# A change to a kernel

A Trainium2 kernel in Tile. Each change is traced through the code before it is run; then its result is given, and at the end why.

## The inputs

From the reference program:

~~~python
D_MODEL = 2048
BATCH = 1
SEQ = 512
DEPTH = 1
HEAD_DIM = 128
A_Q_HEADS = 8
A_KV_HEADS = 2
A_GROUP = A_Q_HEADS // A_KV_HEADS
WINDOW = 128
A_BLOCK = 128
B_HEADS = 8
GRID_W = 64
WIN_H = 8
WIN_W = 16
Q_COL_BLOCK = 16
K_COL_SPAN = Q_COL_BLOCK + WIN_W
D_FF = 5632
CONV_W = 3
ROPE_THETA = 10000.0
EPS = 1e-6
NEG = -1e30
A_Q_DIM = A_Q_HEADS * HEAD_DIM
A_KV_DIM = A_KV_HEADS * HEAD_DIM
B_DIM = B_HEADS * HEAD_DIM
IN_SPLITS = [A_Q_DIM, A_KV_DIM, A_KV_DIM, B_DIM, B_DIM, B_DIM, D_MODEL, D_MODEL]
IN_COLS = sum(IN_SPLITS)
kernel_name = "hybrid_window_gqa_natten_convglu"
_drawn_inputs = setup_inputs
def setup_inputs(seed: int = 0) -> dict:
    key = jax.random.key(seed)
    ks = jax.random.split(key, 20)
    f32 = jnp.float32
    def nrm(k, shape, scale):
        return jax.random.normal(k, shape, f32) * scale
    L = DEPTH
    return {
        "x": jax.random.normal(ks[0], (BATCH, SEQ, D_MODEL), f32),
        "norm_mix": 1.0 + nrm(ks[1], (L, D_MODEL), 0.02),
        "w_in": nrm(ks[2], (L, D_MODEL, IN_COLS), D_MODEL ** -0.5),
        "a_q_norm": 1.0 + nrm(ks[3], (L, HEAD_DIM), 0.02),
        "a_k_norm": 1.0 + nrm(ks[4], (L, HEAD_DIM), 0.02),
        "a_sink": nrm(ks[5], (L, A_Q_HEADS), 0.5),
        "b_q_norm": 1.0 + nrm(ks[6], (L, HEAD_DIM), 0.02),
        "b_k_norm": 1.0 + nrm(ks[7], (L, HEAD_DIM), 0.02),
        "b_rpb": nrm(ks[8], (L, B_HEADS, 2 * WIN_H - 1, 2 * WIN_W - 1), 0.1),
        "w_branch_a": nrm(ks[9], (L, A_Q_DIM, D_MODEL), A_Q_DIM ** -0.5),
        "w_branch_b": nrm(ks[10], (L, B_DIM, D_MODEL), B_DIM ** -0.5),
        "w_out": nrm(ks[11], (L, D_MODEL, D_MODEL), D_MODEL ** -0.5),
        "norm_ffn": 1.0 + nrm(ks[12], (L, D_MODEL), 0.02),
        "w_up": nrm(ks[13], (L, D_MODEL, 2 * D_FF), D_MODEL ** -0.5),
        "conv_w": nrm(ks[14], (L, CONV_W, 2 * D_FF), CONV_W ** -0.5),
        "conv_b": nrm(ks[15], (L, 2 * D_FF), 0.01),
        "w_down": nrm(ks[16], (L, D_FF, D_MODEL), D_FF ** -0.5),
    }
def setup_inputs(seed=0):
    import zlib
    import numpy as np
    out = dict(_drawn_inputs(seed))
    spreads = {}
    factors = {'norm_mix': 8.0,
     'a_q_norm': 8.0,
     'a_k_norm': 8.0,
     'a_sink': 8.0,
     'b_q_norm': 8.0,
     'b_k_norm': 8.0,
     'b_rpb': 6.726,
     'norm_ffn': 3.904,
     'conv_b': 7.769}
    for name, (base, spread) in spreads.items():
        noise = np.random.default_rng([zlib.crc32(name.encode()), seed]).standard_normal(out[name].shape)
        drawn = base * np.exp(spread * noise) if base else spread * noise
        out[name] = __import__('jax').numpy.asarray(drawn.astype(out[name].dtype))
    for name, factor in factors.items():
        out[name] = (out[name] * factor).astype(out[name].dtype)
    return out
~~~

## The kernel

This version passes the check below.

~~~python
import math
from collections import deque
from contextlib import ExitStack
from functools import partial
import concourse.bass as bass
import concourse.tile as tile
from concourse import mybir
from concourse.masks import make_identity
from concourse._compat import with_exitstack
F32 = mybir.dt.float32
F32R = mybir.dt.float32r
AF = mybir.ActivationFunctionType
ALU = mybir.AluOpType
AX = mybir.AxisListType
PSUM = bass.MemoryType.PSUM
P = 128
D = 2048
S = 512
NT = S // P
KD = D // P
D_FF = 5632
HD = 128
EPS = 1e-6
ISQ = 1.0 / math.sqrt(HD)
SMALLS = (("gffn", 16), ("gqb", 1), ("gkb", 1), ("sink", 8), ("gqa", 128), ("gka", 128),
          ("cos", 256), ("sin", 256), ("mask_a", 384), ("mask_b", 112),
          ("conv_w", 264), ("conv_b", 88))
N_SLOTS, N_P = 62, 6
C_QA, C_KVA, C_QB, C_KB, C_VB, C_GA, C_GB = 0, 1024, 1536, 2560, 3584, 4608, 6656
@with_exitstack
def trunk_kernel(
    ctx: ExitStack,
    tc: tile.TileContext,
    x, x_t, w_in, w_branch_a, w_branch_b, w_out, w_up, w_down,
    norm_mix, small_in, bias_b,
    out,
):
    nc = tc.nc
    pool = lambda name, bufs, **kw: ctx.enter_context(tc.tile_pool(name=name, bufs=bufs, **kw))
    const = pool("const", 1)
    wst = pool("wst", 3)
    big = pool("big", 1)
    tmp = pool("tmp", 1)
    small = pool("small", 4)
    att_ctx = ExitStack()
    attp = lambda name, bufs, **kw: att_ctx.enter_context(tc.tile_pool(name=name, bufs=bufs, **kw))
    att = attp("att", 1)
    banks = {
        "mm": attp("pmm", 4, space=PSUM),
        "at": attp("pat", 3, space=PSUM),
        "tr": attp("ptr", 1, space=PSUM),
    }
    def slot(dt=F32):
        return big.tile([P, S], dt, tag="s", name="s", bufs=N_SLOTS)
    def scratch():
        return tmp.tile([P, S], F32, tag="t", name="t", bufs=4)
    def bank(tag):
        return banks[tag].tile([P, S], F32, tag=tag, name=tag)
    def mm(o, l, r, start, stop):
        nc.tensor.matmul(o, l, r, start=start, stop=stop, skip_group_check=True)
    gmix = const.tile([P, KD], F32, tag="gmix", name="gmix")
    nc.sync.dma_start(gmix, norm_mix)
    ident = const.tile([P, P], F32, tag="ident", name="ident")
    make_identity(nc, ident)
    mhalf = const.tile([P, 16], F32, tag="mhalf", name="mhalf")
    nc.gpsimd.memset(mhalf, -0.5)
    ones = const.tile([P, P], F32, tag="ones", name="ones")
    nc.gpsimd.memset(ones, 1.0)
    nsink = const.tile([P, 8], F32, tag="nsink", name="nsink")
    smalls = const.tile([P, small_in.shape[1]], F32, tag="smalls", name="smalls")
    part, at = {}, 0
    for name, width in SMALLS:
        part[name] = smalls[:, at:at + width]
        at += width
    gffn, gqb, gkb, mb = part["gffn"], part["gqb"], part["gkb"], part["mask_b"]
    gqa, gka, sink_s, ma, cb = part["gqa"], part["gka"], part["sink"], part["mask_a"], part["conv_b"]
    cw = part["conv_w"].rearrange("p (f w) -> p f w", w=3)
    cos_s = part["cos"].rearrange("p (t f) -> p t f", t=NT)
    sin_s = part["sin"].rearrange("p (t f) -> p t f", t=NT)
    def load_smalls():
        nc.sync.dma_start(smalls, small_in)
        nc.vector.tensor_scalar(nsink, sink_s, -1.0, None, op0=ALU.mult)
    steps, stream, queue = [], [], deque()
    def step(layout, w, cols, acts, evac, k0=0, nk=KD, before=None, pre=None, post=None, rate=2):
        width = sum(n for _, n in cols)
        kpb = 1024 // width
        steps.append((layout, kpb, width, nk, acts, evac, before, pre, post, rate))
        for k in range(0, nk, kpb):
            stream.append((w, k0 + k, kpb, cols))
    staged = deque()
    def stage():
        if not stream:
            return
        w, k, kpb, cols = stream.pop(0)
        raw = wst.tile([P, 1024], F32, tag="raw", name="raw", bufs=3)
        hi = wst.tile([P, 1024], F32R, tag="hi", name="hi", bufs=2)
        lo = wst.tile([P, 1024], F32R, tag="lo", name="lo", bufs=2)
        view, at = raw.rearrange("p (a n) -> p a n", a=kpb), 0
        for c, n in cols:
            nc.sync.dma_start(
                view[:, :, at:at + n],
                w[k * P:(k + kpb) * P, c:c + n].rearrange("(a p) n -> p a n", p=P))
            at += n
        nc.scalar.copy(hi, raw)
        nc.vector.tensor_tensor(lo, raw, hi.bitcast(F32), ALU.subtract)
        staged.append((hi.rearrange("p (a n) -> p a n", a=kpb),
                       lo.rearrange("p (a n) -> p a n", a=kpb)))
    def run_queued(n):
        for _ in range(min(n, len(queue))):
            queue.popleft()()
    def run_step(layout, kpb, width, nk, acts, evac, before, pre, post, rate):
        if pre:
            pre()
        outs = width // P if layout == "f" else NT
        ps = [bank("mm") for _ in range(outs)]
        for kb in range(nk // kpb):
            if before:
                before(kb)
            if not staged:
                stage()
            hi, lo = staged.popleft()
            stage()
            run_queued(rate)
            for o in range(outs):
                for a in range(kpb):
                    k = kb * kpb + a
                    ah, al = acts[k]
                    c = slice(o * P, (o + 1) * P)
                    if layout == "f":
                        lh, ll, rh, rl = hi[:, a, c], lo[:, a, c], ah, al
                    else:
                        lh, ll, rh, rl = ah[:, c], al[:, c], hi[:, a], lo[:, a]
                    dst = ps[o] if layout == "f" else ps[o][:, :width]
                    mm(dst, lh, rh, k == 0, False)
                    mm(dst, lh, rl, False, False)
                    mm(dst, ll, rh, False, k == nk - 1)
        for o in range(outs):
            evac(o, ps[o])
        if post:
            post()
    def split(src, alloc=slot, g=None):
        hi, lo = alloc(F32R), alloc(F32R)
        if g is None:
            nc.scalar.copy(hi, src)
            nc.vector.tensor_tensor(lo, src, hi.bitcast(F32), ALU.subtract)
        else:
            nc.scalar.activation(hi, src, AF.Copy, scale=g)
            nc.vector.scalar_tensor_tensor(
                lo, src, g, hi.bitcast(F32), op0=ALU.mult, op1=ALU.subtract)
        return hi, lo
    def rs_from(ss, n, count):
        nc.vector.tensor_scalar(ss, ss, 1.0 / count, EPS, op0=ALU.mult, op1=ALU.add)
        nc.gpsimd.tensor_tensor(ss, ss, mhalf[:, :n], ALU.pow)
    def square_sum(sums, t, n, src):
        nc.scalar.activation(scratch(), src, AF.Square, accum_out=sums[:, t, n:n + 1])
    def row_factor(name, sums):
        rs = const.tile([P, NT], F32, tag="rs" + name, name="rs")
        nc.vector.tensor_reduce(rs, sums, AX.X, ALU.add)
        rs_from(rs, NT, D)
        b = bank("tr" if "tr" in banks else "mm")
        for t in range(NT):
            dg = scratch()[:, :P]
            nc.vector.tensor_scalar(dg, ident, rs[:, t:t + 1], None, op0=ALU.mult)
            nc.tensor.matmul(b[:, t * P:(t + 1) * P], ones, dg, start=True, stop=True)
        row = const.tile([P, S], F32, tag="row" + name, name="row")
        nc.scalar.copy(row, b)
        return rs, row
    hT, h2T, rows = [], [], {}
    sums_m = const.tile([P, NT, 4], F32, tag="sums", name="sums")
    sums_f = const.tile([P, NT, 4], F32, tag="sums2", name="sums")
    def load_hT(kb):
        for k in range(4 * kb, 4 * kb + 4):
            xt = slot()
            nc.sync.dma_start(xt, x_t[k * P:(k + 1) * P])
            hT.append(split(xt, g=gmix[:, k:k + 1]))
    def load_rows(kb):
        for i in range(3 * kb, min(3 * kb + 3, 16)):
            n, t = i // NT, i % NT
            xs = slot()
            nc.sync.dma_start(xs, x[t * P:(t + 1) * P, n * 512:(n + 1) * 512])
            square_sum(sums_m, t, n, xs)
        if kb == 0:
            load_smalls()
        if kb == 6:
            rows["rs"], rows["m"] = row_factor("m", sums_m)
    def head_square(ps, nh, t, sums):
        raw = att.tile([P, 4, HD], F32, tag="qr", name="qr", bufs=6)
        nc.scalar.activation(raw[:, :nh], ps[:, :nh * HD].rearrange("p (h d) -> p h d", d=HD),
                             AF.Copy, scale=rows["rs"][:, t:t + 1])
        sq = scratch().rearrange("p (h d) -> p h d", d=HD)
        nc.scalar.activation(sq[:, :nh], raw[:, :nh], AF.Square)
        rs = sums[:, t, :nh]
        nc.vector.tensor_reduce(rs, sq[:, :nh], AX.X, ALU.add)
        rs_from(rs, nh, HD)
        return raw
    def head_norm(raw, nh, t, sums):
        nc.vector.tensor_tensor(
            raw[:, :nh], raw[:, :nh],
            sums[:, t, :nh].unsqueeze(2).to_broadcast([P, nh, HD]), ALU.mult)
    def rotary(raw, nh, g, t):
        nc.vector.tensor_tensor(
            raw[:, :nh], raw[:, :nh], g.unsqueeze(1).to_broadcast([P, nh, HD]), ALU.mult)
        r4 = raw.rearrange("p h (two f) -> p h two f", two=2)[:, :nh]
        a = scratch().rearrange("p (h two f) -> p h two f", two=2, f=HD // 2)[:, :nh]
        b = scratch().rearrange("p (h two f) -> p h two f", two=2, f=HD // 2)[:, :nh]
        cs = cos_s[:, t].unsqueeze(1).unsqueeze(1).to_broadcast([P, nh, 2, HD // 2])
        sn = sin_s[:, t].unsqueeze(1).unsqueeze(1).to_broadcast([P, nh, 2, HD // 2])
        nc.vector.tensor_tensor(a, r4, cs, ALU.mult)
        nc.vector.tensor_tensor(b, r4, sn, ALU.mult)
        nc.vector.tensor_tensor(r4[:, :, 0], a[:, :, 0], b[:, :, 1], ALU.subtract)
        nc.vector.tensor_tensor(r4[:, :, 1], a[:, :, 1], b[:, :, 0], ALU.add)
    def heads_T(tiles, h, g=None, grid=False):
        b = bank("tr")
        bv = b.rearrange("p (j r c) -> p r j c", j=4, r=8)
        for t in range(NT):
            o = bv[:, 2 * t:2 * t + 2] if grid else b[:, t * P:(t + 1) * P]
            nc.tensor.transpose(o, tiles[t][:, h], ident)
        return split(b, g=g)
    def row_heads(cols, nh, rotate, finish, on_evac=None, then=(), **kw):
        tiles, sums, res = [None] * NT, small.tile([P, NT, 4], F32, tag="rq", name="rq", bufs=3), [None] * nh
        def evac(t, ps):
            if on_evac:
                on_evac(t, ps)
            tiles[t] = head_square(ps, nh, t, sums)
        def rows_of(t):
            head_norm(tiles[t], nh, t, sums)
            if rotate is not None:
                rotary(tiles[t], nh, rotate, t)
        def head(h):
            res[h] = finish(tiles, h)
        def post():
            queue.extend(partial(rows_of, t) for t in range(NT))
            queue.extend(partial(head, h) for h in range(nh))
            queue.extend(then)
        step("t", w_in, cols, hT, evac, post=post, **kw)
        return res
    def v_b(pair, late, **kw):
        raws, res = [], [None] * 2
        def evac(m, ps):
            v = slot()
            nc.scalar.copy(
                v.rearrange("p (j r c) -> p j r c", j=4, r=8),
                ps.rearrange("p (r j c) -> p j r c", j=4, r=8))
            raws.append(v)
        def head(h):
            v = raws[h].rearrange("p (j r c) -> p j r c", j=4, r=8)
            nc.vector.tensor_tensor(
                v, v, rows["m"].rearrange("p (r j c) -> p j r c", j=4, r=8), ALU.mult)
            b = bank("tr")
            for j in range(4):
                nc.tensor.transpose(
                    b[:, j * P:(j + 1) * P], raws[h][:, j * P:(j + 1) * P], ident)
            res[h] = split(b)
        heads = [partial(head, h) for h in range(2)]
        step("f", w_in, [(C_VB + pair * 256, 256)], hT, evac,
             post=None if late else lambda: queue.extend(heads), **kw)
        return res, heads
    def kq_b(pair, v):
        def finish(tiles, h):
            return heads_T(tiles, h, gqb if h < 2 else gkb, grid=True)
        def run(i):
            h = pair * 2 + i
            out_b[h] = attention_b(h, res[i], res[2 + i], v[i])
        res = row_heads(
            [(C_QB + pair * 256, 256), (C_KB + pair * 256, 256)], 4, None, finish,
            then=[partial(run, 0), partial(run, 1)])
    def kv_a(**kw):
        vh, vl = [], []
        def evac_v(t, ps):
            if t % 2 == 0:
                vh.append(slot(F32R))
                vl.append(slot(F32R))
            half = slice((t % 2) * 256, (t % 2) * 256 + 256)
            rs = rows["rs"][:, t:t + 1]
            nc.scalar.activation(vh[-1][:, half], ps[:, 256:], AF.Copy, scale=rs)
            nc.vector.scalar_tensor_tensor(
                vl[-1][:, half], ps[:, 256:], rs, vh[-1][:, half].bitcast(F32),
                op0=ALU.mult, op1=ALU.subtract)
        k = row_heads([(C_KVA, 512)], 2, gka, heads_T, on_evac=evac_v, **kw)
        return k, (vh, vl)
    def q_a(half, k, v):
        def run(i):
            h = half * 4 + i
            out_a[h] = attention_a(h, res[i], k, v)
        res = row_heads([(C_QA + half * 512, 512)], 4, gqa, heads_T,
                        then=[partial(run, i) for i in range(4)])
    def attention(q, k, v_at, add_bias, sink_h=None, grid=False):
        nm = small.tile([P, 4], F32, tag="nm", name="nm")
        sm = small.tile([P, 4], F32, tag="sm", name="sm")
        pr, spans = [], []
        for j in range(4):
            k0, k1 = max(0, j - 1), min(4, j + 2)
            n = (k1 - k0) * P
            b = bank("at")
            qh, ql = q[0][:, j * P:(j + 1) * P], q[1][:, j * P:(j + 1) * P]
            kh, kl = k[0][:, k0 * P:k1 * P], k[1][:, k0 * P:k1 * P]
            mm(b[:, :n], qh, kh, True, False)
            mm(b[:, :n], qh, kl, False, False)
            mm(b[:, :n], ql, kh, False, True)
            s = att.tile([P, 384], F32, tag="p", name="p", bufs=N_P)
            add_bias(j, k0, n, b[:, :n], s[:, :n])
            nc.vector.tensor_reduce(nm[:, j:j + 1], s[:, :n], AX.X, ALU.max, negate=True)
            pr.append(s)
            spans.append((k0, k1, n))
        if sink_h is not None:
            nc.vector.tensor_scalar(nm, nm, nsink[:, sink_h:sink_h + 1], None, op0=ALU.min)
        for j in range(4):
            n = spans[j][2]
            nc.scalar.activation(
                pr[j][:, :n], pr[j][:, :n], AF.Exp, bias=nm[:, j:j + 1], accum_out=sm[:, j:j + 1])
        if sink_h is not None:
            es = small.tile([P, 4], F32, tag="es", name="es")
            nc.scalar.activation(es, nm, AF.Exp, bias=sink_s[:, sink_h:sink_h + 1])
            nc.vector.tensor_tensor(sm, sm, es, ALU.add)
        rc = small.tile([P, 4], F32, tag="rc", name="rc")
        nc.vector.reciprocal(rc, sm)
        for j in range(4):
            n = spans[j][2]
            nc.scalar.activation(pr[j][:, :n], pr[j][:, :n], AF.Copy, scale=rc[:, j:j + 1])
        acc = bank("at")
        for kt in range(4):
            j0, j1 = max(0, kt - 1), min(4, kt + 2)
            n = (j1 - j0) * P
            b = bank("at")
            for j in range(j0, j1):
                off = (kt - spans[j][0]) * P
                nc.tensor.transpose(
                    b[:, (j - j0) * P:(j - j0 + 1) * P], pr[j][:, off:off + P], ident)
            ph = att.tile([P, 384], F32R, tag="ph", name="ph", bufs=2)
            pl = att.tile([P, 384], F32R, tag="pl", name="pl", bufs=2)
            nc.scalar.copy(ph[:, :n], b[:, :n])
            nc.vector.tensor_tensor(pl[:, :n], b[:, :n], ph[:, :n].bitcast(F32), ALU.subtract)
            vh, vl = v_at(kt)
            o = acc[:, j0 * P:j1 * P]
            mm(o, vh, ph[:, :n], kt == 0, False)
            mm(o, vh, pl[:, :n], False, False)
            mm(o, vl, ph[:, :n], False, kt == 3)
        res = slot()
        if grid:
            nc.scalar.copy(
                res.rearrange("p (r j c) -> p j r c", j=4, r=8),
                acc.rearrange("p (j r c) -> p j r c", j=4, r=8))
        else:
            nc.scalar.copy(res, acc)
        return res
    def attention_b(h, q, k, v):
        bias = att.tile([P, 384], F32, tag="bias", name="bias", bufs=2)
        nc.sync.dma_start(bias, bias_b[:, h * 384:(h + 1) * 384])
        def add_bias(j, k0, n, ps, s):
            off = (k0 - j + 1) * P
            m0, nt = ((0, 2), (32, 3), (32, 3), (80, 2))[j]
            nc.vector.scalar_tensor_tensor(
                s, ps, ISQ, bias[:, off:off + n], op0=ALU.mult, op1=ALU.add)
            s4 = s.rearrange("p (i r c) -> p i r c", i=nt, c=16)
            msk = mb[:, m0:m0 + nt * 16].rearrange("p (i c) -> p i c", c=16)
            nc.vector.tensor_tensor(
                s4, s4, msk.unsqueeze(2).to_broadcast([P, nt, 8, 16]), ALU.add)
        return attention(q, k, lambda kt: (v[0][:, kt * P:(kt + 1) * P], v[1][:, kt * P:(kt + 1) * P]),
                         add_bias, grid=True)
    def attention_a(h, q, k, v):
        g = h // 4
        def add_bias(j, k0, n, ps, s):
            off = (k0 - j + 1) * P
            nc.vector.scalar_tensor_tensor(
                s, ps, ISQ, ma[:, off:off + n], op0=ALU.mult, op1=ALU.add)
        def v_at(kt):
            c = (kt % 2) * 256 + g * P
            return v[0][kt // 2][:, c:c + P], v[1][kt // 2][:, c:c + P]
        return attention(q, k[g], v_at, add_bias, sink_h=h)
    out_a, out_b = [None] * 8, [None] * 8
    v_next, late = v_b(0, True, before=load_hT)
    ka, va = kv_a(before=load_rows, then=late)
    q_a(0, ka, va)
    q_a(1, ka, va)
    for pair in range(4):
        kq_b(pair, v_next)
        if pair < 3:
            v_next, _ = v_b(pair + 1, False)
    post = {}
    def end_attention():
        run_queued(len(queue))
        att_ctx.close()
        post["pool"] = pool("post", 1)
        banks.clear()
        banks["mm"] = pool("pmm2", 8, space=PSUM)
    def extra(dt=F32):
        return post["pool"].tile([P, S], dt, tag="e", name="e", bufs=14)
    sga, sgb, merged, oa, ob = {}, {}, [None] * KD, [], []
    def gates(c0, store, base, alloc, **kw):
        def evac(m, ps):
            s = alloc()
            nc.vector.tensor_tensor(s, ps, rows["m"], ALU.mult)
            store[base + m] = s
        step("f", w_in, [(c0 + base * P, 512)], hT, evac, **kw)
    def branch(w, m0, acts, evac, **kw):
        step("f", w, [(m0 * P, 512)], acts, lambda m, ps: evac(m0 + m, ps), nk=8, **kw)
    def evac_a(m, ps):
        s = sga[m]
        nc.scalar.activation(s, s, AF.Sigmoid)
        nc.vector.tensor_tensor(s, ps, s, ALU.mult)
    def evac_b(m, ps):
        s, r = sgb[m], sga[m]
        nc.scalar.activation(s, s, AF.Sigmoid)
        nc.vector.tensor_tensor(s, ps, s, ALU.mult)
        nc.vector.tensor_tensor(r, r, s, ALU.add)
        merged[m] = split(r)
    for blk in range(2):
        gates(C_GA, sga, blk * 4, slot)
    for blk in range(2, 4):
        gates(C_GA, sga, blk * 4, extra, pre=end_attention if blk == 2 else None)
    split_a = lambda: oa.extend(
        split(o, extra if h < 3 else slot) for h, o in enumerate(out_a))
    for blk in range(4):
        branch(w_branch_a, blk * 4, oa, evac_a, pre=split_a if blk == 0 else None)
    for blk in range(4):
        gates(C_GB, sgb, blk * 4, extra if blk == 3 else slot)
    split_b = lambda: ob.extend(split(o) for o in out_b)
    for blk in range(4):
        branch(w_branch_b, blk * 4, ob, evac_b, pre=split_b if blk == 0 else None)
    x2 = [[None] * 4 for _ in range(NT)]
    def project_out(n):
        def pre():
            for t in range(NT):
                x2[t][n] = slot()
                nc.sync.dma_start(x2[t][n], x[t * P:(t + 1) * P, n * 512:(n + 1) * 512])
        def evac(t, ps):
            nc.vector.tensor_tensor(x2[t][n], ps, x2[t][n], ALU.add)
            square_sum(sums_f, t, n, x2[t][n])
        def post():
            for k in range(4 * n, 4 * n + 4):
                b = bank("mm")
                for t in range(NT):
                    nc.tensor.transpose(
                        b[:, t * P:(t + 1) * P], x2[t][n][:, (k % 4) * P:(k % 4 + 1) * P], ident)
                h2T.append(split(b, g=gffn[:, k:k + 1]))
        step("t", w_out, [(n * 512, 512)], merged, evac, pre=pre, post=post)
    for n in range(4):
        project_out(n)
    def conv(idx, ps):
        o, u = slot(), scratch()
        nc.vector.tensor_tensor(u, ps, rows["f"], ALU.mult)
        nc.scalar.activation(o, u, AF.Identity, bias=cb[:, idx:idx + 1], scale=cw[:, idx, 1:2])
        nc.vector.scalar_tensor_tensor(
            o[:, 1:], u[:, :S - 1], cw[:, idx, 0:1], o[:, 1:], op0=ALU.mult, op1=ALU.add)
        nc.vector.scalar_tensor_tensor(
            o[:, :S - 1], u[:, 1:], cw[:, idx, 2:3], o[:, :S - 1], op0=ALU.mult, op1=ALU.add)
        return o
    def up(c):
        tg, acts = [], []
        def evac_gate(m, ps):
            g = conv(c * 4 + m, ps)
            sg = scratch()
            nc.scalar.activation(sg, g, AF.Sigmoid)
            nc.vector.tensor_tensor(g, g, sg, ALU.mult)
            tg.append(g)
        def evac_val(m, ps):
            v = conv(44 + c * 4 + m, ps)
            nc.vector.tensor_tensor(v, tg[m], v, ALU.mult)
            acts.append(split(v))
        def before(kb):
            if c == 0 and kb == 5:
                rows["f"] = row_factor("f", sums_f)[1]
        step("f", w_up, [(c * 512, 512)], h2T, evac_gate, before=before)
        step("f", w_up, [(D_FF + c * 512, 512)], h2T, evac_val)
        return acts
    def down(c, acts, last):
        for n in range(4):
            def evac(t, ps, n=n):
                nc.vector.tensor_tensor(x2[t][n], ps, x2[t][n], ALU.add)
                if last:
                    nc.sync.dma_start(
                        out[t * P:(t + 1) * P, n * 512:(n + 1) * 512], x2[t][n])
            step("t", w_down, [(n * 512, 512)], acts, evac, k0=c * 4, nk=4)
    chunks = D_FF // 512
    prev = up(0)
    for c in range(1, chunks):
        cur = up(c)
        down(c - 1, prev, False)
        prev = cur
    down(chunks - 1, prev, True)
    for st in steps:
        run_step(*st)
def kernel(**inputs):
    import numpy as np
    import concourse.bacc as bacc
    from concourse.bass_utils import run_bass_kernel_spmd
    a = {k: np.asarray(v) for k, v in inputs.items()}
    f = np.float32
    cols = lambda v: np.ascontiguousarray(v.reshape(-1, P).T)
    rep = lambda v: np.ascontiguousarray(np.broadcast_to(v.reshape(1, -1), (P, v.size)))
    half = HD // 2
    inv = (10000.0 ** (-np.arange(half) * (2.0 / HD))).astype(f)
    ang = (np.arange(S, dtype=f)[:, None] * inv[None, :]).astype(np.float64)
    tab = lambda v: np.ascontiguousarray(
        v.astype(f).reshape(NT, P, half).transpose(1, 0, 2))
    qi, ki = np.arange(P)[:, None], np.arange(384)[None, :] - P
    mask_a = np.where(np.abs(qi - ki) <= 128, 0.0, -1e30).astype(f)
    def col_mask(j, t0, t1):
        qc = 16 * j + np.arange(P)[:, None] % 16
        kc = 16 * t0 + np.arange(16 * (t1 - t0))[None, :]
        cs = np.clip(qc - 8, 0, 48)
        return np.where((kc >= cs) & (kc < cs + 16), 0.0, -1e30)
    mask_b = np.concatenate(
        [col_mask(0, 0, 2), col_mask(1, 0, 3), col_mask(3, 2, 4)], axis=1).astype(f)
    rq, cq = np.arange(P) // 16, np.arange(P) % 16
    dr = np.arange(8)[None, None, :, None] - rq[:, None, None, None] + 7
    dc = np.clip(16 * (np.arange(3)[None, :, None, None] - 1)
                 + np.arange(16)[None, None, None, :] - cq[:, None, None, None] + 15, 0, 30)
    bias_b = a["b_rpb"][0][:, dr, dc].transpose(1, 0, 2, 3, 4).reshape(P, 8 * 384)
    smalls = {
        "gffn": cols(a["norm_ffn"][0]), "gqb": cols(a["b_q_norm"][0]),
        "gkb": cols(a["b_k_norm"][0]), "sink": rep(a["a_sink"][0]),
        "gqa": rep(a["a_q_norm"][0]), "gka": rep(a["a_k_norm"][0]),
        "cos": tab(np.cos(ang)), "sin": tab(np.sin(ang)),
        "mask_a": mask_a, "mask_b": mask_b,
        "conv_w": np.ascontiguousarray(a["conv_w"][0].reshape(3, -1, P).transpose(2, 1, 0)),
        "conv_b": cols(a["conv_b"][0]),
    }
    arrays = {
        "x": a["x"][0], "x_t": a["x"][0].T,
        "w_in": a["w_in"][0], "w_branch_a": a["w_branch_a"][0],
        "w_branch_b": a["w_branch_b"][0], "w_out": a["w_out"][0],
        "w_up": a["w_up"][0], "w_down": a["w_down"][0],
        "norm_mix": cols(a["norm_mix"][0]),
        "small": np.concatenate([
            smalls[name].reshape(P, width) for name, width in SMALLS], axis=1),
        "bias_b": bias_b,
    }
    arrays = {f"in_{k}": np.ascontiguousarray(v) for k, v in arrays.items()}
    nc = bacc.Bacc("TRN2", target_bir_lowering=False, num_devices=1)
    args = [nc.dram_tensor(n, v.shape, mybir.dt.from_np(v.dtype), kind="ExternalInput").ap()
            for n, v in arrays.items()]
    args.append(nc.dram_tensor("out_x", (S, D), F32, kind="ExternalOutput").ap())
    with tile.TileContext(nc) as tc:
        trunk_kernel(tc, *args)
    r = run_bass_kernel_spmd(nc, [arrays], core_ids=[0])
    return r.results[0]["out_x"].reshape(1, S, D)
~~~

## The check

Each version is built for the chip and then run in the instruction-level simulator with its race detector on. The run must end, and the outputs must be finite and agree with the reference within bounds. A version can fail by a data race, a semaphore race, a deadlock, NaN or inf, wrong values, a read of memory that it has not written, or a refusal by the build. The simulator fills memory that was never written with NaN and refuses most reads of bytes that still belong to an earlier tile. Tile gives a tile its slot at its first write; tiles of one tag take their slots in the order in which the code first writes them, while other ready work may be reordered; a deadlock over slots is found when the kernel is built.

## Change 1, to the kernel above

~~~diff
--- before.py
+++ after.py
@@ -56,10 +56,15 @@
         return tmp.tile([P, S], F32, tag="t", name="t", bufs=4)
     def bank(tag):
         return banks[tag].tile([P, S], F32, tag=tag, name=tag)
+    def dma(dst, src):
+        tc.keep_in_program_order(nc.sync.dma_start(dst, src))
     def mm(o, l, r, start, stop):
         nc.tensor.matmul(o, l, r, start=start, stop=stop, skip_group_check=True)
     gmix = const.tile([P, KD], F32, tag="gmix", name="gmix")
-    nc.sync.dma_start(gmix, norm_mix)
+    dma(gmix, norm_mix)
+    warm = const.tile([P, 1], F32, tag="warm", name="warm")
+    nc.vector.memset(warm, 0.0)
+    nc.scalar.activation(warm, warm, AF.Square)
     ident = const.tile([P, P], F32, tag="ident", name="ident")
     make_identity(nc, ident)
     mhalf = const.tile([P, 16], F32, tag="mhalf", name="mhalf")
@@ -78,7 +83,7 @@
     cos_s = part["cos"].rearrange("p (t f) -> p t f", t=NT)
     sin_s = part["sin"].rearrange("p (t f) -> p t f", t=NT)
     def load_smalls():
-        nc.sync.dma_start(smalls, small_in)
+        dma(smalls, small_in)
         nc.vector.tensor_scalar(nsink, sink_s, -1.0, None, op0=ALU.mult)
     steps, stream, queue = [], [], deque()
     def step(layout, w, cols, acts, evac, k0=0, nk=KD, before=None, pre=None, post=None, rate=2):
@@ -97,7 +102,7 @@
         lo = wst.tile([P, 1024], F32R, tag="lo", name="lo", bufs=2)
         view, at = raw.rearrange("p (a n) -> p a n", a=kpb), 0
         for c, n in cols:
-            nc.sync.dma_start(
+            dma(
                 view[:, :, at:at + n],
                 w[k * P:(k + kpb) * P, c:c + n].rearrange("(a p) n -> p a n", p=P))
             at += n
@@ -116,8 +121,6 @@
         for kb in range(nk // kpb):
             if before:
                 before(kb)
-            if not staged:
-                stage()
             hi, lo = staged.popleft()
             stage()
             run_queued(rate)
@@ -168,16 +171,25 @@
     hT, h2T, rows = [], [], {}
     sums_m = const.tile([P, NT, 4], F32, tag="sums", name="sums")
     sums_f = const.tile([P, NT, 4], F32, tag="sums2", name="sums")
-    def load_hT(kb):
+    xt = []
+    def load_xT(n):
+        for k in range(len(xt), len(xt) + n):
+            xt.append(slot())
+            dma(xt[k], x_t[k * P:(k + 1) * P])
+    def first_loads():
+        load_xT(1)
+        stage()
+        load_xT(5)
+        stage()
+        load_xT(10)
+    def split_hT(kb):
         for k in range(4 * kb, 4 * kb + 4):
-            xt = slot()
-            nc.sync.dma_start(xt, x_t[k * P:(k + 1) * P])
-            hT.append(split(xt, g=gmix[:, k:k + 1]))
+            hT.append(split(xt[k], g=gmix[:, k:k + 1]))
     def load_rows(kb):
         for i in range(3 * kb, min(3 * kb + 3, 16)):
             n, t = i // NT, i % NT
             xs = slot()
-            nc.sync.dma_start(xs, x[t * P:(t + 1) * P, n * 512:(n + 1) * 512])
+            dma(xs, x[t * P:(t + 1) * P, n * 512:(n + 1) * 512])
             square_sum(sums_m, t, n, xs)
         if kb == 0:
             load_smalls()
@@ -345,7 +357,7 @@
         return res
     def attention_b(h, q, k, v):
         bias = att.tile([P, 384], F32, tag="bias", name="bias", bufs=2)
-        nc.sync.dma_start(bias, bias_b[:, h * 384:(h + 1) * 384])
+        dma(bias, bias_b[:, h * 384:(h + 1) * 384])
         def add_bias(j, k0, n, ps, s):
             off = (k0 - j + 1) * P
             m0, nt = ((0, 2), (32, 3), (32, 3), (80, 2))[j]
@@ -368,7 +380,7 @@
             return v[0][kt // 2][:, c:c + P], v[1][kt // 2][:, c:c + P]
         return attention(q, k[g], v_at, add_bias, sink_h=h)
     out_a, out_b = [None] * 8, [None] * 8
-    v_next, late = v_b(0, True, before=load_hT)
+    v_next, late = v_b(0, True, before=split_hT, pre=first_loads)
     ka, va = kv_a(before=load_rows, then=late)
     q_a(0, ka, va)
     q_a(1, ka, va)
@@ -421,8 +433,8 @@
     def project_out(n):
         def pre():
             for t in range(NT):
-                x2[t][n] = slot()
-                nc.sync.dma_start(x2[t][n], x[t * P:(t + 1) * P, n * 512:(n + 1) * 512])
+                x2[t][n] = extra() if n < 3 else slot()
+                dma(x2[t][n], x[t * P:(t + 1) * P, n * 512:(n + 1) * 512])
         def evac(t, ps):
             nc.vector.tensor_tensor(x2[t][n], ps, x2[t][n], ALU.add)
             square_sum(sums_f, t, n, x2[t][n])
@@ -468,7 +480,7 @@
             def evac(t, ps, n=n):
                 nc.vector.tensor_tensor(x2[t][n], ps, x2[t][n], ALU.add)
                 if last:
-                    nc.sync.dma_start(
+                    dma(
                         out[t * P:(t + 1) * P, n * 512:(n + 1) * 512], x2[t][n])
             step("t", w_down, [(n * 512, 512)], acts, evac, k0=c * 4, nk=4)
     chunks = D_FF // 512
~~~

### Trace

1. Hunks in order.
   - `dma(dst, src)` wraps `nc.sync.dma_start` in `tc.keep_in_program_order`. `gmix` loads through it. A `[P, 1]` tile `warm` in `const` gets a Vector memset and an in-place `AF.Square`.
   - `load_smalls` and the weight load into `raw` use `dma`.
   - `run_step` loses `if not staged: stage()`.
   - `load_hT` becomes `load_xT`, `first_loads` and `split_hT`. All 16 `xt` tiles (tag `s`) load up front, with two `stage()` calls between them. `load_rows` uses `dma`.
   - The `bias` load uses `dma`. The first `v_b` gets `before=split_hT, pre=first_loads`.
   - `project_out` takes `x2[t][n]` from `extra()` (tag `e`, 14 bufs) for n < 3 and from `slot()` for n = 3. The output store uses `dma`.

2. Names and first reads. `xt` is a list defined before `load_xT`, and `range(len(xt), len(xt) + n)` is fixed on entry: 0, then 1..5, then 6..15, so 16 tiles. `split_hT(kb)` reads `xt[4kb..4kb+3]` for kb 0..3 (width 256, kpb 4, nk 16), covering 0..15, each loaded in `pre`. `pre` runs inside `run_step`, after every `step` call has filled `stream`. `extra` is defined above `project_out`.

3. Can `staged.popleft()` meet an empty deque? After `first_loads` it holds chunks 0 and 1. Each trip pops n and stages n+2. At the end `stage` returns on an empty stream while two remain, and the last two trips take them. Steps and stream entries are made together, so the counts match.

4. Staging is now two deep, yet `hi` and `lo` have `bufs=2`. At trip 0, `stage()` traces the write of `hi`#2 before the matmuls that read `hi`#0. In strict code order that would never fit. Is it a deadlock? The copy into `hi`#2 needs the release of `hi`#0, after trip 0's matmuls. Those need `hi`#0, `lo`#0, `hT[0..3]` and mm banks, none of which depends on `hi`#2. The copy is not ready while the matmuls are, and ready work may be moved ahead of it; first writes of one tag keep code order, and no other tag is tied to `hi`. Middle trip n: `run_queued` sits between the copy and the matmuls, but its tasks write no `hi` or `lo`. The last trips stage nothing. No cycle.

5. Ordered DMAs against this. `raw` has 3 bufs: the load of `raw`#(n+3) waits for the copy and subtract of chunk n, which wait for the matmuls of n−2. Their inputs came from DMAs earlier in code. The chain always points backward.

6. The remaining risk is a kept-order DMA that waits for a slot whose release needs a later DMA. Tag `s` has 62 slots. At the start: 16 `xt`; split k holds 16−k of them plus 2(k+1), at most 33. `load_rows` runs with 32 hT plus a few.
   In q_a(1)'s queue: 32 hT, 4 ka, 4 va, 4 v, 4 outputs, 8 q = 56. At pair 2: 32 + 8 out_a + 4 out_b + 4 v + 8 q/k + 2 raws = 58, plus one result. At pair 3: 32+8+6+4+8 = 58, again plus one.
   `split_a`: 59 at its peak. Third C_GB block: 32 + 8 ob sources + 8 sga + 12 sgb = 60. All fit in code order.

7. `project_out`. Under the old allocation, after n = 2: `merged` 32, x2 12, `h2T` 24 = 68, over 62. That relied on step 3's matmuls running ahead to free `merged`. With ordered DMAs the x2 load of n = 3 would precede weight loads those matmuls need. Now the 12 x2 tiles are in `e`, so the count is 32 + 24 = 56, plus 4 for `x2[t][3]` = 60 ≤ 62. That load therefore finds a slot without step 3's matmuls. The post of n = 3 splits 8 more after `merged` has had its last read. The move closes this cycle.

8. Tag `e`, 14 bufs: `sga` 8..15 (8) plus `oa` heads 0..2 (6) = 14. `oa` ends with branch a; four `sgb` tiles make 12. At `project_out(0)` all come free by `evac_b`: its weights were loaded earlier in code. The first x2 loads may wait for these, harmlessly. Then x2 holds 12 to the end, within 14. `x2[t][n]` in `e` has the same `[P, S]` F32 shape, so the `evac`, transposes and `down` are unaffected. The `post` pool is in `ctx` and outlives the stores.

9. The `up` and `down` phase in `s`: h2T 32, x2 4, previous acts 8, gates 4, new acts 8 = 56, plus the value in flight. It fits.

10. `bias` loads in order: 2 bufs; head h waits for head h−2's `add_bias`, code-earlier. Other attention tags, `qr` (6) for example: 4 tiles from q_a(0) are read by tasks run in trips 0..3 of q_a(1), before q_a(1)'s evacuation. `p` has 6 and an attention uses 4, whose last reads precede the next attention's writes.

11. Space, bytes per partition: `big` 126,976; `wst` 28,672; `tmp` 8,192; `const` about 12,000; `small` about 700; the larger of `att` 30,720 and `post` 28,672. The sum is about 207,300 against about 212,800. The slack exceeds 5 KiB, and `warm` adds at most a padded line.

12. `warm` is written by memset before `AF.Square` reads it, legal on ScalarE in SBUF, with neighbours unrelated. Nothing reads its result. Ordering between the early `xt` DMAs and splits comes from Tile's own tracking. The Trainium skill's DMA page says the same queue does not order completion between dependent DMAs, yet no DMA here reads what another wrote without an intermediate engine. Each x2 store waits for the VectorE add by tile dependency.

13. PSUM: banks, start flags and matmul order within each step are unchanged. `mm(dst, ..., k == 0, False)` still opens each group once, each in its own bank.

14. `tc.keep_in_program_order` has no printed body, and its exact acceptance cannot be checked; nothing printed contradicts its use on the returned instruction.

15. Weighing: the riskiest new accesses are the first write of `hi`#(n+2), closed by the matmuls of n depending on nothing staged later, and the x2 load at n = 3, closed by `extra() if n < 3 else slot()` with 60 of 62 slots. A slot deadlock is the only serious alternative. The forecast is a pass.

Verdict before the run: it passes the check (chance of passing: 84 in 100).

### Result

The version passed the check.

## Why change 1 passed

A near version deadlocked:

~~~text
DeadlockException: Deadlock detected!
Tile s_8748 (needed by I-8749, InstDMACopy from kernel.py::60) is waiting for a slot of tag 's' (without tag= or offset=, a tile's tag is its name) of pool 'big' (bufs=62); all of that tag's slots are held by s_7515, s_7516, s_7522, s_7523, s_7529, s_7530, s_7536, s_7537, s_7667, s_7668, s_7674, s_7675, s_7681, s_7682, s_7688, s_7689, s_7819, s_7820, s_7826, s_7827, s_7833, s_7834, s_7840, s_7841, s_7844, s_7846, s_7848, s_7850, s_8113, s_8114, s_8122, s_8123, s_8131, s_8132, s_8140, s_8141, s_8144, s_8146, s_8148, s_8150, s_8413, s_8414, s_8422, s_8423, s_8431, s_8432, s_8440, s_8441, s_8444, [cut]
[cut]
~~~

From that version to this one:

~~~diff
--- before.py
+++ after.py
@@ -434,5 +434,5 @@
         def pre():
             for t in range(NT):
-                x2[t][n] = slot()
+                x2[t][n] = extra() if n < 3 else slot()
                 dma(x2[t][n], x[t * P:(t + 1) * P, n * 512:(n + 1) * 512])
         def evac(t, ps):
~~~

The risky place is the `x2` load of `project_out(3)`. `dma` now keeps sync loads in code order, so this load stands before most weight loads of that step. In the near version `x2[t][n] = slot()` for every n. Three finished projections leave 12 x2 tiles and 24 h2T tiles in tag `s`, beside 32 of `merged`: 68 against 62.

The message shows the stall. The printed holders open with 24 paired tiles, ahead of the first singles, likely `merged[4..15]`. The two chunks staged ahead cover k = 0 to 3, so `merged[0..3]` can be released. Then 24 + 12 + 24 + 2 = 62, and the third x2 tile of n = 3 waits. That is likely `s_8748`: singles begin at `s_7844`, `s_8144` and `s_8444`, so the next group likely begins 300 later and advances by 2. The remaining `merged` tiles need weights whose loads are queued behind the waiting one.

`x2[t][n] = extra() if n < 3 else slot()` puts 12 tiles in tag `e`, which has 14 slots. Tag `s` then needs at most 32 + 24 + 4 = 60, so the load gets its slot without that step's matmuls. The slot counts come from the code; the cycle comes from the message and the ordering call.

On a chip. No chip run of this version is shown, and a pass in the simulator leaves that open.

The trace in hindsight. The forecast was right. Step 7 decided it: 68 tiles under the old allocation, 60 under the new, and a load ahead of the weights that would free `merged`. Step 8 closed the other side, 14 slots of tag `e` against 8 + 6 and then 12. Steps 4 and 14 rested on the scheduler's reordering and on the body of `keep_in_program_order`, which is not printed; the pass settles both for this build. It also settles the slot doubts of steps 6 and 9 and the build's space limit in step 11.

To carry over. When DMAs are pinned to program order, count each tag's live tiles at every DMA that takes a slot: the slots it needs must come free through work whose own loads stand earlier in that order.
